# A change to a kernel

A Trainium2 kernel in Tile. Each change is traced through the code before it is run; then its result is given, and at the end why.

## The inputs

From the reference program:

~~~python
D_MODEL = 2048
BATCH = 1
SEQ = 256
DEPTH = 2
N_MIXERS = 2
BLOCK = 128
NEG_INF = -1e30
RMS_EPS = 1e-6
FOX_HEAD_DIM = 64
FOX_HEADS = D_MODEL // FOX_HEAD_DIM
FOX_WIDTH = FOX_HEADS * FOX_HEAD_DIM
FOX_IN = 4 * FOX_WIDTH + FOX_HEADS
SWA_HEAD_DIM = 64
SWA_Q_HEADS = D_MODEL // SWA_HEAD_DIM
SWA_KV_HEADS = SWA_Q_HEADS // 8
SWA_GROUP = SWA_Q_HEADS // SWA_KV_HEADS
SWA_WINDOW = 128
SWA_WIDTH = SWA_Q_HEADS * SWA_HEAD_DIM
SWA_KV_WIDTH = SWA_KV_HEADS * SWA_HEAD_DIM
SWA_IN = 2 * SWA_WIDTH + 2 * SWA_KV_WIDTH
ROPE_THETA = 500000.0
ROT_DIM = SWA_HEAD_DIM // 4
N_FOX_LAYERS = (DEPTH + 1) // 2
N_SWA_LAYERS = DEPTH // 2
kernel_name = "fox_swa_sink_interleaved_gated_hybrid"
_drawn_inputs = setup_inputs
def setup_inputs(seed: int = 0) -> dict:
    key = jax.random.key(seed)
    ks = jax.random.split(key, 10)
    x = jax.random.normal(ks[0], (BATCH, SEQ, D_MODEL), jnp.float32)
    norm_g = 1.0 + 0.02 * jax.random.normal(ks[1], (DEPTH, D_MODEL), jnp.float32)
    fox_w_in = jax.random.normal(ks[2], (N_FOX_LAYERS, D_MODEL, FOX_IN), jnp.float32) * D_MODEL ** -0.5
    fox_b_f = (jnp.linspace(1.0, 6.0, FOX_HEADS, dtype=jnp.float32)[None, :]
               + 0.1 * jax.random.normal(ks[3], (N_FOX_LAYERS, FOX_HEADS), jnp.float32))
    fox_w_out = jax.random.normal(ks[4], (N_FOX_LAYERS, FOX_WIDTH, D_MODEL), jnp.float32) * FOX_WIDTH ** -0.5
    swa_w_in = jax.random.normal(ks[5], (N_SWA_LAYERS, D_MODEL, SWA_IN), jnp.float32) * D_MODEL ** -0.5
    swa_sinks = 0.5 * jax.random.normal(ks[6], (N_SWA_LAYERS, SWA_Q_HEADS), jnp.float32)
    swa_w_out = jax.random.normal(ks[7], (N_SWA_LAYERS, SWA_WIDTH, D_MODEL), jnp.float32) * SWA_WIDTH ** -0.5
    final_g = 1.0 + 0.02 * jax.random.normal(ks[8], (D_MODEL,), jnp.float32)
    return {"x": x, "norm_g": norm_g, "fox_w_in": fox_w_in, "fox_b_f": fox_b_f,
            "fox_w_out": fox_w_out, "swa_w_in": swa_w_in, "swa_sinks": swa_sinks,
            "swa_w_out": swa_w_out, "final_g": final_g}
def setup_inputs(seed=0):
    import zlib
    import numpy as np
    out = dict(_drawn_inputs(seed))
    spreads = {}
    factors = {'norm_g': 6.62, 'swa_sinks': 60.662, 'final_g': 8.166}
    for name, (base, spread) in spreads.items():
        noise = np.random.default_rng([zlib.crc32(name.encode()), seed]).standard_normal(out[name].shape)
        drawn = base * np.exp(spread * noise) if base else spread * noise
        out[name] = __import__('jax').numpy.asarray(drawn.astype(out[name].dtype))
    for name, factor in factors.items():
        out[name] = (out[name] * factor).astype(out[name].dtype)
    return out
~~~

## The kernel

This version passes the check below. Parts that the changes do not touch are left out, as marked.

~~~python
from contextlib import ExitStack
import numpy as np
import concourse.bass as bass
import concourse.tile as tile
from concourse import mybir
from concourse.masks import make_identity
from concourse._compat import with_exitstack
F32 = mybir.dt.float32
F32R = mybir.dt.float32r
AF = mybir.ActivationFunctionType
ALU = mybir.AluOpType
AX = mybir.AxisListType
P = 128
S = 256
D = 2048
KT = D // P
H = 32
HD = 64
KVH = 4
ROT = 16
EPS = 1e-6
HP = 200
WARM = 7
V_PARTS = (1, (1, 1), 1, 2, 2, 3, 3, 2)
QK_PARTS = (1, (1, 1), 1, 2, 2, 4, 4)
NORM0 = 74
FORGET = 8
FORGOT = 22
SINK = 8
BIAS = 14
SCALE_DUE = 8
FOX_DUE = ((21, 51), (51, 82), 111)
FOX_ODD = ((21, 51), (51, 82), 118)
FOX_FIRST = ((58, 94, 14, 32), (75, 109), 125)
FOX_NEXT = ((26, 54), (56, 86), 116)
SWA_DUE = ((35, 64), (52, 80), 90)
SECOND = 10
HALVES = 2
QBUFS = 1
KBUFS = 1
WBUFS = 5
LOOK = WBUFS - 2
NEG = -1e30
LOWEST = -3.4e38
SCALE = HD ** -0.5
@with_exitstack
def trunk(
    ctx: ExitStack,
    tc: tile.TileContext,
    xt_d: bass.AP,
# ... lines 51 to 62 left out
):
    nc = tc.nc
    def mm(*args, **kw):
        tc.keep_in_program_order(nc.tensor.matmul(*args, **kw))
    def transpose(out, in_, ident):
        tc.keep_in_program_order(nc.tensor.transpose(out, in_, ident))
    cpool = ctx.enter_context(tc.tile_pool(name="const", bufs=1))
    g_sb = cpool.tile([P, 3, KT], F32, name="g_sb")
    nc.scalar.dma_start(out=g_sb, in_=g_d)
    big = ctx.enter_context(tc.tile_pool(name="big", bufs=1))
    wpool = ctx.enter_context(tc.tile_pool(name="weights", bufs=WBUFS))
    work = ctx.enter_context(tc.tile_pool(name="work", bufs=2))
    dram = ctx.enter_context(tc.tile_pool(name="dram", bufs=1, space=bass.MemoryType.DRAM))
    ps_acc = ctx.enter_context(tc.tile_pool(name="ps_acc", bufs=2, space=bass.MemoryType.PSUM))
    ps_s = ctx.enter_context(tc.tile_pool(name="ps_s", bufs=1, space=bass.MemoryType.PSUM))
    ps_t = ctx.enter_context(tc.tile_pool(name="ps_t", bufs=2, space=bass.MemoryType.PSUM))
    xs = big.tile([P, KT, 2, S], F32R, name="xs")
    ys = big.tile([P, KT, 2, S], F32R, name="ys")
    xT = big.tile([P, KT, S], F32, name="xT")
    clock = [0]
    due = {}
    def after(steps, fn):
        due.setdefault(clock[0] + max(steps, 1), []).append(fn)
    def tick():
        clock[0] += 1
        for fn in due.pop(clock[0], ()):
            with tc.high_priority(HP):
                fn()
    ones = cpool.tile([P, P], F32, name="ones")
    nc.vector.memset(ones, 1.0)
    warm = ps_s.tile([P, 2, 512], F32, tag="S", name="warm")[:, 0, :]
    for _ in range(WARM):
        mm(warm[:, 0:P], ones, ones, start=True, stop=True)
    def fill_where_not(ap, pattern, base, mult):
        return nc.gpsimd.affine_select(
            out=ap, in_=ap, compare_op=ALU.is_ge, fill=NEG, base=base,
            pattern=pattern, channel_multiplier=mult,
        )
    def inv_rms(sums, name, ps):
        for i, a in enumerate(sums):
            mm(ps[:, 0:S], ones, a, start=i == 0, stop=i == len(sums) - 1)
        v = cpool.tile([P, S], F32, tag="rms_v", name=f"v_{name}")
        nc.vector.tensor_scalar(v, ps[:, 0:S], 1.0 / D, EPS, op0=ALU.mult, op1=ALU.add)
        both = cpool.tile([P, S + 2], F32, tag="rms_r", name=f"r_{name}", bufs=2)
        r = both[:, 0:S]
        nc.scalar.activation(r, v, AF.Ln)
        nc.scalar.activation(r, r, AF.Exp, scale=-0.5)
        t = cpool.tile([P, S], F32, tag="rms_t", name=f"t_{name}")
        nc.vector.scalar_tensor_tensor(out=t, in0=r, scalar=-0.5, in1=r, op0=ALU.mult, op1=ALU.mult)
        nc.vector.tensor_mul(t, t, v)
        nc.vector.scalar_tensor_tensor(out=r, in0=t, scalar=1.5, in1=r, op0=ALU.add, op1=ALU.mult)
        for th in range(2):
            nc.vector.tensor_tensor_reduce(
                out=t[:, 0:P], in0=r[:, th * P : (th + 1) * P], in1=ident, scale=1.0, scalar=0.0,
                op0=ALU.mult, op1=ALU.add, accum_out=both[:, S + th : S + th + 1],
            )
        return both
    def split_x(kt, layer):
        g = g_sb[:, layer, kt : kt + 1]
        nc.scalar.activation(xs[:, kt, 0, :], xT[:, kt, :], AF.Copy, scale=g)
        nc.vector.scalar_tensor_tensor(
            out=xs[:, kt, 1, :], in0=xT[:, kt, :], scalar=g, in1=xs[:, kt, 0, :].bitcast(F32),
            op0=ALU.mult, op1=ALU.subtract,
        )
    class Unit:
        def __init__(self, pieces, kind, consume, n=256, acts=None, halves=True, stages=(), acc=None, apart=None):
            self.kind, self.consume, self.n, self.halves = kind, consume, n, halves
            self.stages, self.acc = stages, acc or (ps_acc, "acc")
            self.apart = apart
            self.acts = xs if acts is None else acts
            self.parts, kt = [], 0
            for src, sizes in pieces:
                off = 0
                for s in sizes:
                    self.parts.append((src, off, sum(sizes), kt, s))
                    off += s
                    kt += s
            assert kt == KT
            self.ps = [None, None]
    loaded = {}
    state = {}
    asked = set()
    def ask(unit, p, eng):
        src, off, total, _, _ = unit.parts[p]
        n = unit.n
        if off == 0 and (unit, p) not in asked:
            asked.add((unit, p))
            given = unit.stages[p] if p < len(unit.stages) else None
            if given is None:
                raw = wpool.tile([P, 1024], F32, tag="wraw", name="wraw", bufs=4)
            else:
                pool, tag, size, bufs = given
                raw = pool.tile([P, size], F32, tag=tag, name="wraw", bufs=bufs)
# ... lines 156 to 165 left out
    def load(unit, p):
        src, off, _, _, s = unit.parts[p]
# ... lines 168 to 170 left out
        w = wpool.tile([P, 2048], F32R, tag="w", name="w")
# ... lines 172 to 178 left out
    def block(unit, p, c):
        _, _, _, kt0, s = unit.parts[p]
        w, a = loaded[unit, p], unit.acts
        if p == 0 and (c == 0 or unit.apart):
            pool, tag, banks = unit.apart if c == 1 else (*unit.acc, 2)
            ps = pool.tile([P, banks, 512], F32, tag=tag, name="acc")
# ... lines 185 to 189 left out
        both, ps = unit.ps[c], unit.ps[c][:, 0:n]
        cs = slice(c * P, (c + 1) * P)
        def operands(i):
            kt = kt0 + i
            if unit.kind == "tok":
                return a[:, kt, 0, cs], a[:, kt, 1, cs], w[:, i]
            return w[:, i, 0, cs], w[:, i, 1, cs], a[:, kt]
        first, last = kt0 == 0, kt0 + s == KT
        ops = [operands(i) for i in range(s)]
        def done():
            if p < len(unit.parts) - 1:
                return
            if unit.apart:
                unit.consume(c, both)
            elif c == 1 and unit.kind == "tok":
                for i in range(2):
                    unit.consume(i, unit.ps[i])
            elif c == 1:
                unit.consume(unit.both)
        def narrow():
            for i, (_, sl, mv) in enumerate(ops):
                mm(ps, sl, mv[:, 0, :], start=False, stop=last and i == s - 1)
                if i % 2:
                    tick()
            done()
        if unit.halves:
            for i, (sh, _, mv) in enumerate(ops):
                mm(both, sh, mv.rearrange("p h n -> p (h n)"), start=first and i == 0, stop=False)
                if i % 2:
                    tick()
# ... lines 220 to 222 left out
        if n == 512:
            for i, (sh, sl, mv) in enumerate(ops):
                mm(ps, sh, mv[:, 0, :], start=first and i == 0, stop=False)
                mm(ps, sh, mv[:, 1, :], start=False, stop=False)
                tick()
                mm(ps, sl, mv[:, 0, :], start=False, stop=last and i == s - 1)
                tick()
        else:
            for i, (sh, sl, mv) in enumerate(ops):
                mm(ps, sh, mv[:, 0, :], start=first and i == 0, stop=False)
                mm(ps, sl, mv[:, 0, :], start=False, stop=False)
            for i, (sh, _, mv) in enumerate(ops):
                mm(ps, sh, mv[:, 1, :], start=False, stop=last and i == s - 1)
                tick()
        done()
        return lambda: None
    def low_half(ps):
        s = work.tile([P, 2, S], F32, tag="half", name="half", bufs=HALVES)
        nc.scalar.copy(s, ps[:, :, S : 2 * S])
        return s
    def each(row):
        return row.unsqueeze(1).to_broadcast([P, 2, S])
    def quarters(src):
        return [(src[q // 2][:, q % 2 * 4 : q % 2 * 4 + 4, :], [4]) for q in range(4)]
    def whole(src, kind, consume, **kw):
        return Unit(quarters(src), kind, consume, **kw)
    def silu(z):
        e = work.tile([P, 2, S], F32, tag="gate_e", name="gate_e", bufs=1)[:, 0 : z.shape[1], :]
        nc.scalar.activation(e, z, AF.Abs)
        nc.scalar.activation(e, e, AF.Exp, scale=-1.0)
        nc.scalar.activation(e, e, AF.Ln, bias=1.0)
        nc.vector.scalar_tensor_tensor(
            out=e, in0=z, scalar=0.0, in1=e, op0=ALU.min, op1=ALU.subtract
        )
        nc.scalar.activation(e, e, AF.Exp)
        nc.vector.tensor_mul(z, z, e)
    def gate_consumer(get_r, group):
        def consume(ps):
            g = group.gt = work.tile([P, 2, S], F32, tag="gt", name="gt", bufs=3)
            nc.vector.tensor_add(g, ps[:, :, 0:S], low_half(ps))
            nc.vector.tensor_mul(g, g, each(get_r()[:, 0:S]))
            silu(g)
        return consume
    BLK = ((slice(0, P), 0), (slice(P, 3 * P), 1))
    def exps(st, nm):
        l = work.tile([P, 2, 2], F32, tag="l", name="l")
        for hh in range(2):
            for rng, qb in BLK:
                nc.scalar.activation(
                    st[:, hh, rng], st[:, hh, rng], AF.Exp,
                    bias=nm[:, qb, hh : hh + 1], accum_out=l[:, qb, hh : hh + 1],
                )
        return l
    def normalise(st, l):
        rl = work.tile([P, 2, 2], F32, tag="rl", name="rl")
        nc.vector.reciprocal(rl, l)
        for hh in range(2):
            for rng, qb in BLK:
                nc.vector.tensor_scalar_mul(st[:, hh, rng], st[:, hh, rng], rl[:, qb, hh : hh + 1])
    def fold(st, l):
        rl = work.tile([P, 2, 2], F32, tag="rl", name="rl")
        nc.vector.reciprocal(rl, l)
        first, second, third = (st[:, :, i * P : (i + 1) * P] for i in range(3))
        for hh in range(2):
            nc.scalar.mul(first[:, hh], first[:, hh], rl[:, 0, hh : hh + 1])
        nc.vector.tensor_add(second, second, third)
        for hh in range(2):
            nc.scalar.mul(second[:, hh], second[:, hh], rl[:, 1, hh : hh + 1])
    TOP, BOTTOM = slice(0, HD), slice(HD, P)
    def stack_q(t):
        q2 = work.tile([P, 2, 2, S], F32R, tag="q2", name="q2", bufs=QBUFS)
        for hh, (w, other) in enumerate(((TOP, BOTTOM), (BOTTOM, TOP))):
            nc.scalar.copy(q2[w, :, hh, :], t[w])
            nc.vector.tensor_sub(q2[other, :, hh, :], t[w], q2[w, :, hh, :].bitcast(F32))
        return [q2[:, j] for j in range(2)]
    class Pair:
        def __init__(self, j, operands, scale, soft, prepare):
            self.j, self.operands, self.scale, self.soft = j, operands, scale, soft
            self.prepare = prepare
        def early(self):
            self.bias = self.prepare()
        def product(self, out, hh, qb, keys):
            q2, kk = self.operands()
            mm(out, q2[:, hh, qb * P : (qb + 1) * P], kk[hh][:, :, 0:keys], start=True, stop=True)
        def reduce(self, high, hh, rng, qb):
            st = self.st[:, hh, rng]
            nc.vector.tensor_tensor_reduce(
                out=st, in0=high, in1=st, scale=self.scale, scalar=LOWEST,
                op0=ALU.add, op1=ALU.max, accum_out=self.mx[:, qb, hh : hh + 1],
            )
        def s(self):
            self.st = work.tile([P, 2, 3 * P], F32, tag="st", name="st")
            self.mx = work.tile([P, 2, 2], F32, tag="mx", name="mx")
            rng, qb = BLK[1]
            ps = ps_s.tile([P, 2, 512], F32, tag="S", name="ps_s")
            for hh in range(2):
                self.product(ps[:, hh], hh, qb, S)
            nc.vector.tensor_add(self.st[:, :, rng], ps[:, :, S:], self.bias[:, :, rng])
            for hh in range(2):
                self.reduce(ps[:, hh, 0:S], hh, rng, qb)
            after(self.second, self.s_first)
        def s_first(self):
            rng, qb = BLK[0]
            ps = ps_s.tile([P, 2, 512], F32, tag="S", name="ps_s")[:, 0, :]
            ps = ps.rearrange("p (h a k) -> p h a k", h=2, k=P)
            for hh in range(2):
                self.product(ps[:, hh], hh, qb, P)
            nc.vector.tensor_add(self.st[:, :, rng], ps[:, :, 1, :], self.bias[:, :, rng])
            for hh in range(2):
                self.reduce(ps[:, hh, 0, :], hh, rng, qb)
            self.soft(self.st, self.mx)
        def t(self, hh, group):
            pt = ps_t.tile([P, 512], F32, tag="T", name="pt")
            for b in range(3):
                transpose(pt[:, b * P : (b + 1) * P], self.st[:, hh, b * P : (b + 1) * P], ident)
            nc.scalar.copy(group.new_pts(self.j, hh)[:, hh, self.j, :], pt[:, 0 : 3 * P])
        def later(self, group, s, t, second=SECOND, bias=BIAS):
            self.second = second
            after(s - bias, self.early)
            after(s, self.s)
            after(t, lambda: self.t(0, group))
            after(t + 4, lambda: self.t(1, group))
    class JointPair(Pair):
        def s(self):
            self.st = work.tile([P, 2, 3 * P], F32, tag="st", name="st")
            self.mx = work.tile([P, 2, 2], F32, tag="mx", name="mx")
            ps = ps_s.tile([P, 2, 512], F32, tag="S", name="ps_s2")
            first = ps[:, :, S:].rearrange("p h (a k) -> p h a k", k=P)
            q2, kk = self.operands()
            for hh in range(2):
                self.product(first[:, hh], hh, 0, P)
            for hh in range(2):
                for part in range(2):
                    mm(
                        ps[:, hh, 0:S], q2[:, hh, P : 2 * P], kk[hh][:, part, :],
                        start=part == 0, stop=part == 1,
                    )
            (rng0, _), (rng1, _) = BLK
            nc.vector.tensor_add(self.st[:, :, rng0], first[:, :, 1, :], self.bias[:, :, rng0])
            for hh in range(2):
                self.reduce(first[:, hh, 0, :], hh, rng0, 0)
            for hh in range(2):
                nc.vector.tensor_tensor_reduce(
                    out=self.st[:, hh, rng1], in0=ps[:, hh, 0:S], in1=self.bias[:, hh, rng1],
                    scale=self.scale, scalar=LOWEST, op0=ALU.add, op1=ALU.max,
                    accum_out=self.mx[:, 1, hh : hh + 1],
                )
            self.soft(self.st, self.mx)
        def later(self, group, s, t):
            after(s, self.s)
            after(t, lambda: self.both_t(group))
        def both_t(self, group):
            pt = ps_t.tile([P, 512], F32, tag="T", name="pt_w")
            pt = pt.rearrange("p (h b k) -> p h b k", h=2, b=2)
            for hh in range(2):
                for b in range(2):
                    transpose(pt[:, hh, b, :], self.st[:, hh, b * P : (b + 1) * P], ident)
            pts = group.new_pts(self.j, 0)[:, :, self.j, :]
            nc.scalar.copy(pts[:, :, 0:P], pt[:, :, 0, :])
            nc.vector.tensor_mul(
                pts[:, :, P:].rearrange("p h (b k) -> p h b k", b=2),
                pt[:, :, 1, :].unsqueeze(2).to_broadcast([P, 2, 2, P]),
                apart.unsqueeze(1).to_broadcast([P, 2, 2, P]),
            )
    class Group:
        pts_home = work, "pts"
        def new_pts(self, j, hh):
            if j == hh == 0:
                pool, tag = self.pts_home
                self.pts = pool.tile([P, 2, 2, 3 * P], F32, tag=tag, name="pts", bufs=1)
            return self.pts
        def attend(self, kt, due, together, same):
            self.kt = kt
            for j, steps in enumerate(due[0:2]):
                self.pair(j).later(self, *steps)
            if together:
                after(due[2], lambda: self.values(together, same))
        def values(self, together, same):
            psys = []
            for G in together:
                psy = ps_t.tile([P, 512], F32, tag="T", name="psy")
                psys.append(psy)
                for js in [slice(0, 2)] if same else [slice(j, j + 1) for j in range(2)]:
                    for hh in range(2):
                        o = psy[hh * HD : (hh + 1) * HD, :].rearrange("p (j n) -> p j n", j=2)[:, js, :]
                        p = G.pts[:, hh, js, :]
                        v = [G.v_of(js.start, b, hh) for b in range(2)]
                        mm(o, v[0], p[:, :, 0:S], start=True, stop=False)
                        mm(o[:, :, P:S], v[1], p[:, :, S : 3 * P], start=False, stop=True)
            for G, psy in zip(together, psys):
                y = G.gt
                out = ys[:, G.kt : G.kt + 2]
                nc.vector.tensor_mul(y, psy.rearrange("p (j n) -> p j n", j=2), y)
                nc.scalar.copy(out[:, :, 0, :], y)
                nc.vector.tensor_sub(out[:, :, 1, :], y, out[:, :, 0, :].bitcast(F32))
    fox_scope = tc.tile_pool(name="fox", bufs=2)
    fox = fox_scope.__enter__()
    r0 = lambda: state["r0"]
    negc_d = dram.tile([H, 3 * P], F32, name="negc_d")
    cq = fox.tile([P, 2, H], F32, name="cq", bufs=1)
    once = fox.tile([P, 2, 3 * P], F32, tag="bc", name="once").rearrange("p a b -> p (a b)")
    ones_row, z, a = (once[0:H, i * S : (i + 1) * S] for i in range(3))
    nc.gpsimd.memset(ones_row, 1.0)
    def forget(zt):
        pt = ps_t.tile([P, 512], F32, tag="T", name="pt_z")
        for th in range(2):
            transpose(pt[0:H, th * P : (th + 1) * P], zt[:, th, :], ident)
        nc.vector.tensor_scalar_add(z, pt[0:H, 0:S], bf_sb)
        nc.scalar.activation(a, z, AF.Abs)
        nc.scalar.activation(a, a, AF.Exp, scale=-1.0)
        nc.scalar.activation(a, a, AF.Ln, bias=1.0)
        nc.vector.scalar_tensor_tensor(out=z, in0=z, scalar=0.0, in1=a, op0=ALU.min, op1=ALU.subtract)
        c = fox.tile([H, S], F32, name="c", bufs=1)
        nc.vector.tensor_tensor_scan(c, ones_row, z, 0.0, op0=ALU.mult, op1=ALU.add)
        nc.vector.tensor_scalar_mul(a, c, -1.0)
        nc.gpsimd.dma_start(out=negc_d[:, 0:P], in_=a[:, 0:P])
        nc.gpsimd.dma_start(out=negc_d[:, P : 3 * P], in_=a)
        def back():
            pt = ps_t.tile([P, 512], F32, tag="T", name="pt_c")
            for th in range(2):
                transpose(pt[:, th * H : (th + 1) * H], c[:, th * P : (th + 1) * P], ident[0:H, 0:H])
            state["forgot"] = True
            nc.vector.tensor_copy(cq, pt[:, 0 : 2 * H].rearrange("p (t h) -> p t h", t=2))
        after(FORGOT, back)
    def scaled(out, ps, scale):
        nc.scalar.activation(out, ps[:, 0:256], AF.Copy, scale=scale)
        nc.vector.scalar_tensor_tensor(
            out=out, in0=ps[:, 256:512], scalar=scale, in1=out, op0=ALU.mult, op1=ALU.add
        )
    class FoxGroup(Group):
        def __init__(self, g):
            self.g = g
        def q(self, ps):
            t = fox.tile([P, 2, S], F32, tag="q", name="q", bufs=1)
            nc.vector.tensor_add(t, ps[:, :, 0:S], low_half(ps))
            nc.vector.tensor_mul(t, t, each(state["r08"][:, 0:S]))
            self.qT = stack_q(t)
        def k(self, ps):
            t = fox.tile([P, 2, S], F32, tag="k", name="k", bufs=1)
            nc.vector.tensor_add(t, ps[:, :, 0:S], low_half(ps))
            nc.vector.tensor_mul(t, t, each(r0()[:, 0:S]))
            kk = self.kT = fox.tile([P, 2, 2, 2, S], F32R, tag="kk", name="kk", bufs=KBUFS)
            for hh, (w, other) in enumerate(((TOP, BOTTOM), (BOTTOM, TOP))):
                nc.scalar.copy(kk[w, :, hh, 0, :], t[w])
                nc.scalar.copy(kk[other, :, hh, 0, :], t[w])
                high = kk[w, :, hh, 0, :].bitcast(F32)
                nc.vector.tensor_sub(kk[w, :, hh, 1, :], t[w], high)
                nc.vector.tensor_sub(kk[other, :, hh, 1, :], t[w], high)
            due = (FOX_FIRST, FOX_NEXT, FOX_DUE, FOX_ODD)[min(self.g, 2 + self.g % 2)] if self.g < 7 else FOX_DUE
            alone = self.g in (0, 7)
            if self.g % 2 and not alone:
                self.pts_home = fox, "pts_odd"
            mates = (self,) if alone else () if self.g % 2 else (groups[self.g - 1], self)
            self.attend(2 * self.g, due, mates, False)
        def v_pair(self, other):
            def consume(c, ps):
                if c == 0:
                    self.vt = fox.tile([P, 2, 512], F32, tag="vg", name="vg", bufs=1)
                    self.vg, other.vg = [None, None], [None, None]
                nc.scalar.mul(self.vt[:, c, :], ps, r0()[:, S + c : S + c + 1])
                self.vg[c], other.vg[c] = (self.vt[:, c, i * 256 : (i + 1) * 256] for i in range(2))
            return consume
        def v(self, c, ps):
            if c == 0:
                self.vt = fox.tile([P, 2, 512], F32, tag="vg", name="vg", bufs=1)
                self.vg = [None, None]
            vg = self.vg[c] = self.vt[:, c, 0:256]
            if self.g > 0:
                scaled(vg, ps, r0()[:, S + c : S + c + 1])
                return
            r = r0()[:, S + c : S + c + 1]
            nc.scalar.mul(self.vt[:, c, 0 : 256 + H], ps[:, 0 : 256 + H], r)
            if c == 1:
                zt = self.vt[:, :, 256 : 256 + H]
                after(FORGET, lambda: forget(zt))
        def pair(self, j):
            h0 = 4 * self.g + 2 * j
            def bias():
                assert "forgot" in state
                bc = fox.tile([P, 2, 3 * P], F32, tag="bc", name="bc")
                nc.gpsimd.dma_start(out=bc, in_=negc_d[h0 : h0 + 2, :].partition_broadcast(P))
                for hh in range(2):
                    diagonal = bc[:, hh, :].rearrange("p (b k) -> p b k", k=P)[:, 0:3:2, :]
                    filled = fill_where_not(diagonal, [[0, 2], [-1, P]], 0, 1)
                if h0 == SINK:
                    with tc.issue_after(filled.ins):
                        nc.gpsimd.dma_start(out=state["sink"], in_=sink_d.partition_broadcast(P))
                return bc
            def soft(st, mx):
                c2 = cq[:, :, h0 : h0 + 2]
                nc.vector.tensor_add(mx, mx, c2)
                nc.vector.tensor_sub(mx, c2, mx)
                normalise(st, exps(st, mx))
            def operands():
                return self.qT[j], (self.kT[:, j, 0], self.kT[:, j, 1])
            return Pair(j, operands, 1.0, soft, bias)
        def v_of(self, j, b, hh):
            return self.vg[b][:, (2 * j + hh) * HD : (2 * j + hh + 1) * HD]
    def cut(source, sizes):
        sizes = [list(n) if isinstance(n, tuple) else [n] for n in sizes]
        ends = np.cumsum([sum(n) for n in sizes]).tolist()
        return [(source(b - sum(n), b), n) for b, n in zip(ends, sizes)]
    units = []
    groups = [FoxGroup(g) for g in range(8)]
    for g, G in enumerate(groups):
# ... lines 528 to 549 left out
        G.units = [uq, uk, ug]
# ... lines 551 to 561 left out
        def consumer(u):
            def consume(ps):
                x = xT[:, 2 * u : 2 * u + 2, :]
                nc.vector.tensor_add(x, low_half(ps), x)
                nc.vector.tensor_add(x, ps[:, :, 0:S], x)
                for c in range(2):
                    done(2 * u + c)
            return consume
        first = [
            whole(src[u], "wgt", consumer(u), acts=ys, acc=(ps_s, "S") if u == 2 else None)
            for u in range(3)
        ]
        return first + [whole(src[u], "wgt", consumer(u), acts=ys) for u in range(3, 8)]
    def square_into(sums, m):
        s = work.tile([P, 2, S], F32, tag="half", name="sq", bufs=HALVES)[:, 0, :]
        nc.scalar.activation(s, xT[:, m, :], AF.Square)
        if m == 0:
            acc = cpool.tile([P, S], F32, tag="ssq", name="acc", bufs=2)
            sums.append(acc)
            nc.gpsimd.tensor_copy(acc, s)
        else:
            nc.gpsimd.tensor_add(sums[0], sums[0], s)
    sums1, sums2 = [], []
    swa = None
    def to_layer1(m):
        split_x(m, 1)
        square_into(sums1, m)
        if m == KT - 1:
            def norm():
                nonlocal swa
                fox_scope.__exit__(None, None, None)
                swa = ctx.enter_context(tc.tile_pool(name="swa", bufs=2))
                state["r1"] = r = inv_rms(
                    sums1, "n1", ps_s.tile([P, 2, 512], F32, tag="S", name="ps_n1")[:, 0, :]
                )
                rope = swa.tile([P, 2, S], F32, name="rope_c", bufs=1)
                nc.sync.dma_start(out=rope, in_=rope_d)
                nc.vector.tensor_mul(rope, rope, r[:, 0:S].unsqueeze(1).to_broadcast([P, 2, S]))
                state["rr"] = rope
                after(20, tail_residual)
            after(19, norm)
    FM = KT - 2
    tail = {}
    def tail_residual():
        pt = ps_t.tile([P, 512], F32, tag="T", name="pt_r")
        for th in range(2):
            for j in range(2):
                o = (2 * th + j) * P
                transpose(pt[:, o : o + P], xT[:, FM + j, th * P : (th + 1) * P], ident)
        tail["x"] = swa.tile([P, 2, 2 * P], F32, name="tail_x", bufs=1)
        nc.scalar.copy(tail["x"], pt.rearrange("p (t f) -> p t f", t=2))
    def to_end(m):
        square_into(sums2, m)
        nc.scalar.mul(xT[:, m, :], xT[:, m, :], g_sb[:, 2, m : m + 1])
        if m == FM - 1:
            tail["g"] = work.tile([P, 2, S], F32, tag="gate_e", name="tail_g", bufs=1)[:, 0, :]
            nc.sync.dma_start(out=tail["g"], in_=tail_g_d.partition_broadcast(P))
            def columns():
                ps = ps_s.tile([P, 2, 512], F32, tag="S", name="ps_cols")[:, 0, :]
                for th in range(2):
                    mm(
                        ps[:, th : th + 1], sums2[0][:, th * P : (th + 1) * P], ones[:, 0:1],
                        start=True, stop=True,
                    )
                tail["ss"] = work.tile([P, 2], F32, tag="mx", name="tail_ss")
                nc.vector.tensor_scalar(
                    tail["ss"], ps[:, 0:2], 1.0 / D, EPS, op0=ALU.mult, op1=ALU.add
                )
            after(16, columns)
    def finish(th, ps):
        t = slice(th * P, (th + 1) * P)
        x = tail["x"][:, th, :]
        nc.vector.tensor_add(x, ps[:, 0 : 2 * P], x)
        rest = work.tile([P, 2, 3 * P], F32, tag="st", name="rest").rearrange("p a b -> p (a b)")
        xg, sq = rest[:, 0:S], rest[:, S : 2 * S]
        ss, v, r, w = (work.tile([P, 1], F32, tag=f"tail{i}", name=f"tail{i}") for i in range(4))
        nc.vector.tensor_tensor_reduce(
            out=sq, in0=x, in1=x, scale=1.0, scalar=0.0, op0=ALU.mult, op1=ALU.add, accum_out=ss
        )
        nc.vector.tensor_scalar(
            v, ss, 1.0 / D, tail["ss"][:, th : th + 1], op0=ALU.mult, op1=ALU.add
        )
        nc.scalar.activation(r, ss, AF.Ln, scale=1.0 / D, bias=tail["ss"][:, th : th + 1])
        nc.scalar.activation(r, r, AF.Exp, scale=-0.5)
        nc.vector.scalar_tensor_tensor(out=w, in0=r, scalar=-0.5, in1=r, op0=ALU.mult, op1=ALU.mult)
        nc.vector.tensor_scalar(w, w, v, 1.5, op0=ALU.mult, op1=ALU.add)
        nc.vector.tensor_mul(r, r, w)
        nc.vector.tensor_mul(xg, x, tail["g"])
        def scale():
            rows = ps_s.tile([P, 2, 512], F32, tag="S", name="rows")[:, 0, :]
            mm(rows[:, 0:P], r.to_broadcast([P, P]), ident, start=True, stop=True)
            nc.scalar.mul(xg, xg, r)
            nc.scalar.dma_start(out=tail_d[th], in_=xg)
            scaled = wpool.tile([P, 2048], F32, tag="w", name="scaled")
            scaled = scaled[:, 0 : FM * P].rearrange("p (m t) -> p m t", t=P)
            m0 = 0
            for i, n in enumerate((2, 4, 4, 4)):
                m1 = m0 + n
                nc.vector.tensor_mul(
                    scaled[:, m0:m1, :], xT[:, m0:m1, t],
                    rows[:, 0:P].unsqueeze(1).to_broadcast([P, n, P]),
                )
                eng = (nc.sync, nc.scalar)[i % 2]
                eng.dma_start(out=out_d[th, :, m0:m1, :], in_=scaled[:, m0:m1, :])
                m0 = m1
        if th == 0:
            after(SCALE_DUE, scale)
        else:
            scale()
    fox_units = units
    first_out = out_units(fox_out_d, to_layer1)
    r1 = lambda: state["r1"]
    hr = ROT // 2
    PARTNER = [i ^ hr if i < ROT else i for i in range(32)]
    def rotate(ps):
        rr = state["rr"]
        t = swa.tile([P, 2, S], F32, tag="rot_t", name="rot_t", bufs=1)
        nc.vector.tensor_add(t, ps[:, :, 0:S], low_half(ps))
        u = swa.tile([P, 2, S], F32, tag="rot", name="rot", bufs=1)
        nc.vector.stream_shuffle(
            u.rearrange("p c s -> p (c s)"), t.rearrange("p c s -> p (c s)"), PARTNER
        )
        nc.vector.tensor_mul(t, t, each(rr[:, 0, :]))
        nc.vector.tensor_mul(u, u, each(rr[:, 1, :]))
        return t, u
    def swa_k(ps):
        kk = state["kk"] = swa.tile([P, KVH, 2, S], F32R, name="kk", bufs=1)
        t, u = rotate(ps)
        for c in range(2):
            ks = work.tile([P, 2, S], F32, tag="gt", name="ks", bufs=3)
            nc.vector.tensor_add(ks[TOP, 0, :], t[TOP, c], u[TOP, c])
            nc.vector.tensor_add(ks[BOTTOM, 1, :], t[BOTTOM, c], u[BOTTOM, c])
            nc.scalar.copy(ks[BOTTOM, 0, :], ks[TOP, 0, :])
            nc.scalar.copy(ks[TOP, 1, :], ks[BOTTOM, 1, :])
            out = kk[:, 2 * c : 2 * c + 2]
            nc.scalar.copy(out[:, :, 0, :], ks)
            nc.vector.tensor_sub(out[:, :, 1, :], ks, out[:, :, 0, :].bitcast(F32))
    def swa_v(c, ps):
        if c == 0:
            state["vs"] = swa.tile([P, 2, 256], F32, name="vs", bufs=1)
        scaled(state["vs"][:, c, :], ps, r1()[:, S + c : S + c + 1])
    class SwaGroup(Group):
        def __init__(self, u):
            self.u = u
        def q(self, ps):
            if self.u % 2:
                self.pts_home = swa, "pts_odd"
            t, u = rotate(ps)
            nc.vector.tensor_add(t, t, u)
            self.qT = stack_q(t)
            self.attend(2 * self.u, SWA_DUE, (self.other, self) if self.u % 2 else (), True)
        def pair(self, j):
            h0 = 4 * self.u + 2 * j
            kv = self.u // 2
            def soft(st, mx):
                sk = sink[:, h0 : h0 + 2].unsqueeze(1).to_broadcast([P, 2, 2])
                nc.vector.tensor_tensor(out=mx, in0=mx, in1=sk, op=ALU.max)
                nc.vector.tensor_scalar_mul(mx, mx, -1.0)
                es = work.tile([P, 2, 2], F32, tag="es", name="es")
                nc.vector.tensor_add(es, mx, sk)
                nc.scalar.activation(es, es, AF.Exp)
                l = exps(st, mx)
                nc.vector.tensor_add(l, l, es)
                fold(st, l)
            def operands():
                kk = state["kk"][:, kv]
                return self.qT[j], (kk, kk)
            pair = JointPair(j, operands, SCALE, soft, None)
            pair.bias = smask.unsqueeze(1).to_broadcast([P, 2, 3 * P])
            return pair
        def v_of(self, j, b, hh):
            kv = self.u // 2
            return state["vs"][:, b, kv * HD : (kv + 1) * HD]
    swa_units = [whole(swa_in_d[8], "wgt", swa_k), whole(swa_in_d[9], "tok", swa_v)]
    swa_groups = [SwaGroup(u) for u in range(8)]
    for u, G in enumerate(swa_groups):
        G.other = swa_groups[u - u % 2]
        swa_units.append(whole(swa_in_d[u], "wgt", G.q))
        swa_units.append(whole(swa_in_d[10 + u], "wgt", gate_consumer(r1, G)))
    last_out = out_units(swa_out_d, to_end)
    last_out[7] = whole(
        swa_out_d[7], "tok", finish, acts=ys, halves=False, apart=(ps_acc, "acc", 2)
    )
    XP = [(0, 1), (1, 3), (3, 4), (4, 6), (6, 8), (8, 12), (12, 16)]
    PLAN = (
# ... lines 747 to 749 left out
    def load_x(q):
        a, b = XP[q]
        eng = nc.scalar if q == 1 else nc.sync
        eng.dma_start(out=xT[:, a:b, :], in_=xt_d[:, a:b, :])
    ssq0 = work.tile([P, 2, S], F32, tag="gate_e", name="ssq0", bufs=1)
    def square_x(j):
        x2 = xT[:, 2 * j : 2 * j + 2, :]
        if j == 0:
            nc.scalar.activation(ssq0, x2, AF.Square)
            return
        sq = work.tile([P, 2, S], F32, tag="gt", name="sq", bufs=3)
        nc.scalar.activation(sq, x2, AF.Square)
        nc.vector.tensor_add(ssq0, ssq0, sq)
        if j == 7:
            nc.vector.tensor_add(ssq0[:, 0, :], ssq0[:, 0, :], ssq0[:, 1, :])
    def norm0():
        state["r0"] = r = inv_rms(
            [ssq0[:, 0, :]], "n0", ps_t.tile([P, 512], F32, tag="T", name="ps_n0")
        )
        r08 = cpool.tile([P, S], F32, name="r08")
        nc.vector.tensor_scalar_mul(r08, r[:, 0:S], SCALE)
        state["r08"] = r08
    def in_turn(units):
        return [(u, p) for u in units for p in range(len(u.parts))]
    def out_stream(units):
        early = [(u, p) for u in units[0:3] for p in range(3)] + [(u, 3) for u in units[0:3]]
        return early + in_turn(units[3:])
# ... lines 777 to 784 left out
    def fetch(upto):
        while fetched[0] < min(upto, len(stream)):
            load(*stream[fetched[0]])
            fetched[0] += 1
    nc.scalar.preload_act_table_set("natural_log_exp_and_others")
    after(NORM0, norm0)
    for what, n in ((step[0], int(step[1:])) for step in PLAN.split()):
        if what == "x":
# ... lines 793 to 795 left out
        elif what == "l":
            with tc.issue_after(state["split"].ins):
                split_x(n, 0)
        elif what == "q":
            with tc.issue_after(state["split"].ins):
                square_x(n)
        else:
            fetch(n)
    bf_sb = cpool.tile([H, 1], F32, name="bf_sb")
    nc.gpsimd.dma_start(out=bf_sb, in_=bf_d)
    ident = cpool.tile([P, P], F32, name="ident")
    make_identity(nc, ident)
    smask = cpool.tile([P, 3 * P], F32, name="smask")
    nc.gpsimd.memset(smask, 0.0)
    fill_where_not(smask[:, 0:P], [[-1, P]], 0, 1)
    fill_where_not(smask[:, P : 2 * P], [[1, P]], -1, -1)
    fill_where_not(smask[:, 2 * P : 3 * P], [[-1, P]], 0, 1)
    apart = cpool.tile([P, 2, P], F32, name="apart")
    nc.gpsimd.memset(apart, 1.0)
    for b, (base, pattern, mult) in enumerate(((-1, -1, 1), (0, 1, -1))):
        nc.gpsimd.affine_select(
            out=apart[:, b, :], in_=apart[:, b, :], compare_op=ALU.is_ge, fill=0.0, base=base,
            pattern=[[pattern, P]], channel_multiplier=mult,
        )
    sink = cpool.tile([P, H], F32, name="sink")
    state["sink"] = sink
    paired = fox_units[fox_units.index(groups[2].units[0]):] + first_out[3:] + last_out[3:7]
    paired += swa_units
    paired = {u for u in paired if u.halves}
    prev, held = None, []
    for i, (u, p) in enumerate(stream):
        if u in paired:
            if p % 2 == 0:
                if prev is not None:
                    block(*prev, 1)()
                    prev = None
                fetch(i + WBUFS)
            held += [block(u, p, c) for c in range(2)]
            if p % 2:
                for k, narrow in enumerate(held):
                    narrow()
                    if k == 1:
                        fetch(i + WBUFS)
                held = []
            continue
        fetch(i + 1 + LOOK)
        if u is last_out[7]:
            if p == 0 and prev is not None:
                block(*prev, 1)()
            block(u, p, 0)()
            continue
        block(u, p, 0)()
        if prev is not None:
            block(*prev, 1)()
        prev = (u, p)
    for p in range(len(last_out[7].parts)):
        block(last_out[7], p, 1)()
def _units(w, n, per):
    k, cols = w.shape
    w = w.reshape(k // P // per, per, P, cols // n, n)
    return np.ascontiguousarray(w.transpose(3, 0, 2, 1, 4))
def _rope():
    half = ROT // 2
    inv = (np.float32(500000.0) ** (-np.arange(half, dtype=np.float32) / np.float32(half))).astype(np.float32)
    ang = inv[:, None] * np.arange(S, dtype=np.float32)[None, :]
    cos, sin = np.cos(ang), np.sin(ang)
    t = np.zeros((2, 2, HD, S), np.float32)
    t[0] = 1.0
    t[0, :, :half], t[0, :, half:ROT] = cos, cos
    t[1, :, :half], t[1, :, half:ROT] = -sin, sin
    return np.ascontiguousarray(t.reshape(2, P, S).transpose(1, 0, 2))
def _layout(x, norm_g, fox_w_in, fox_b_f, fox_w_out, swa_w_in, swa_sinks, swa_w_out, final_g):
# ... lines 868 to 871 left out
    xt = x[0].T.reshape(KT, P, S).transpose(1, 0, 2)
    g = np.concatenate([norm_g, final_g[None]], 0).reshape(3, KT, P).transpose(2, 0, 1)
    fox = _units(win[:, : 4 * D], 256, 8)
    vf = np.concatenate([win[:, 2 * D : 2 * D + 256], win[:, 4 * D :]], 1).reshape(KT, P, 256 + H)
# ... lines 876 to 888 left out
def kernel(**inputs):
# ... lines 890 to 895 left out
    for name, a in _layout(**inputs).items():
        arrays[f"in_{name}_dram"] = a
        args.append(nc.dram_tensor(f"in_{name}_dram", a.shape, _mybir.dt.from_np(a.dtype), kind="ExternalInput").ap())
    for i, shape in enumerate(((2, P, KT - 2, P), (2, P, 2 * P))):
        args.append(nc.dram_tensor(f"out_{i}_dram", shape, F32, kind="ExternalOutput").ap())
# ... lines 901 to 907 left out
~~~

## The check

Each version is built for the chip and then run in the instruction-level simulator with its race detector on. The run must end, and the outputs must be finite and agree with the reference within bounds. A version can fail by a data race, a semaphore race, a deadlock, NaN or inf, wrong values, a read of memory that it has not written, or a refusal by the build. The simulator fills memory that was never written with NaN and refuses most reads of bytes that still belong to an earlier tile. Tile gives a tile its slot at its first write; tiles of one tag take their slots in the order in which the code first writes them, while other ready work may be reordered; a deadlock over slots is found when the kernel is built. The race detector takes semaphore waits and drains, with what follows from them, as order. Queue order serves between TensorE's matmuls and transposes, except in the row-tile case below; on another engine it does not order a compute instruction's write after an earlier compute instruction's read, whatever the distance. It also counts as data races, when nothing orders them, two engines on one PSUM bank and 32-partition quadrant, reads included; two matmuls from different row tiles of one tiling mode into one bank and quadrant; and two Pool instructions in which different Q7 cores both read or both write the same 16 partitions, the cores being counted from each operand's start partition. A wait on an engine's compute instruction covers its earlier compute instructions. Most reads of SBUF or PSUM bytes last written under another tensor's name are refused, padding included.

## Change 1, to the kernel above

~~~diff
--- before.py
+++ after.py
@@ -279,15 +279,12 @@
         for hh in range(2):
             for rng, qb in BLK:
                 nc.vector.tensor_scalar_mul(st[:, hh, rng], st[:, hh, rng], rl[:, qb, hh : hh + 1])
-    def fold(st, l):
+    def normalise_rows(st, l):
         rl = work.tile([P, 2, 2], F32, tag="rl", name="rl")
         nc.vector.reciprocal(rl, l)
-        first, second, third = (st[:, :, i * P : (i + 1) * P] for i in range(3))
         for hh in range(2):
-            nc.scalar.mul(first[:, hh], first[:, hh], rl[:, 0, hh : hh + 1])
-        nc.vector.tensor_add(second, second, third)
-        for hh in range(2):
-            nc.scalar.mul(second[:, hh], second[:, hh], rl[:, 1, hh : hh + 1])
+            for rng, qb in BLK:
+                nc.scalar.mul(st[:, hh, rng], st[:, hh, rng], rl[:, qb, hh : hh + 1])
     TOP, BOTTOM = slice(0, HD), slice(HD, P)
     def stack_q(t):
         q2 = work.tile([P, 2, 2, S], F32R, tag="q2", name="q2", bufs=QBUFS)
@@ -372,17 +369,9 @@
             after(s, self.s)
             after(t, lambda: self.both_t(group))
         def both_t(self, group):
-            pt = ps_t.tile([P, 512], F32, tag="T", name="pt_w")
-            pt = pt.rearrange("p (h b k) -> p h b k", h=2, b=2)
-            for hh in range(2):
-                for b in range(2):
-                    transpose(pt[:, hh, b, :], self.st[:, hh, b * P : (b + 1) * P], ident)
-            pts = group.new_pts(self.j, 0)[:, :, self.j, :]
-            nc.scalar.copy(pts[:, :, 0:P], pt[:, :, 0, :])
-            nc.vector.tensor_mul(
-                pts[:, :, P:].rearrange("p h (b k) -> p h b k", b=2),
-                pt[:, :, 1, :].unsqueeze(2).to_broadcast([P, 2, 2, P]),
-                apart.unsqueeze(1).to_broadcast([P, 2, 2, P]),
+            turned = group.new_pts(self.j, 0)[:, group.u % 2 * 2 + self.j]
+            nc.vector.transpose(
+                turned.rearrange("p h k -> p (h k)"), self.st.rearrange("p h k -> p (h k)")
             )
     class Group:
         pts_home = work, "pts"
@@ -410,11 +399,12 @@
                         mm(o, v[0], p[:, :, 0:S], start=True, stop=False)
                         mm(o[:, :, P:S], v[1], p[:, :, S : 3 * P], start=False, stop=True)
             for G, psy in zip(together, psys):
-                y = G.gt
-                out = ys[:, G.kt : G.kt + 2]
-                nc.vector.tensor_mul(y, psy.rearrange("p (j n) -> p j n", j=2), y)
-                nc.scalar.copy(out[:, :, 0, :], y)
-                nc.vector.tensor_sub(out[:, :, 1, :], y, out[:, :, 0, :].bitcast(F32))
+                nc.vector.tensor_mul(G.gt, psy.rearrange("p (j n) -> p j n", j=2), G.gt)
+                self.spread(G)
+        def spread(self, G):
+            y, out = G.gt, ys[:, G.kt : G.kt + 2]
+            nc.scalar.copy(out[:, :, 0, :], y)
+            nc.vector.tensor_sub(out[:, :, 1, :], y, out[:, :, 0, :].bitcast(F32))
     fox_scope = tc.tile_pool(name="fox", bufs=2)
     fox = fox_scope.__enter__()
     r0 = lambda: state["r0"]
@@ -700,12 +690,17 @@
         if c == 0:
             state["vs"] = swa.tile([P, 2, 256], F32, name="vs", bufs=1)
         scaled(state["vs"][:, c, :], ps, r1()[:, S + c : S + c + 1])
+        if c == 1:
+            nc.gpsimd.dma_start(out=vs_d.rearrange("(c p) n -> p c n", c=2), in_=state["vs"])
+            vr = state["vr"] = swa.tile([P, 2 * NB, 256], F32, name="vr", bufs=1)
+            for a in range(NB):
+                nc.gpsimd.dma_start(out=vr[a * B : (a + 1) * B], in_=vs_d.rearrange("(k i) n -> i k n", i=B))
+    B, NB = 32, P // 32
+    vs_d = dram.tile([S, 256], F32, name="vs_d")
     class SwaGroup(Group):
         def __init__(self, u):
             self.u = u
         def q(self, ps):
-            if self.u % 2:
-                self.pts_home = swa, "pts_odd"
             t, u = rotate(ps)
             nc.vector.tensor_add(t, t, u)
             self.qT = stack_q(t)
@@ -722,16 +717,51 @@
                 nc.scalar.activation(es, es, AF.Exp)
                 l = exps(st, mx)
                 nc.vector.tensor_add(l, l, es)
-                fold(st, l)
+                normalise_rows(st, l)
             def operands():
                 kk = state["kk"][:, kv]
                 return self.qT[j], (kk, kk)
             pair = JointPair(j, operands, SCALE, soft, None)
             pair.bias = smask.unsqueeze(1).to_broadcast([P, 2, 3 * P])
             return pair
-        def v_of(self, j, b, hh):
+        def new_pts(self, j, hh):
+            if j == self.u % 2 == 0:
+                self.pts = swa.tile([P, 4, 2, 3 * P], F32, tag="turned", name="turned", bufs=1)
+            return self.other.pts
+        def values(self, together, same):
             kv = self.u // 2
-            return state["vs"][:, b, kv * HD : (kv + 1) * HD]
+            turned, vr = self.other.pts, state["vr"]
+            pair = ps_s.tile([P, 2, 512], F32, tag="S", name="psy_s")
+            banks = [pair[:, 0], pair[:, 1]] + [ps_t.tile([P, 512], F32, tag="T", name="psy") for _ in range(2)]
+            wanted = [
+                [[(0, k) for k in range(a + 1)], [(1, k) for k in range(a, NB + a + 1)]] for a in range(NB)
+            ]
+            wanted = [
+                [(qb, k, k == ks[0][1], k == ks[-1][1]) for ks in two for qb, k in ks] for two in wanted
+            ]
+            for i in range(max(map(len, wanted))):
+                for a in range(NB):
+                    if i >= len(wanted[a]):
+                        continue
+                    qb, k, first, last = wanted[a][i]
+                    rows = slice(a * B, (a + 1) * B)
+                    for hh in range(2):
+                        out = banks[a][hh * HD : (hh + 1) * HD, 0 : 2 * S]
+                        out = out[:, 0 : 8 * B].rearrange("p (n b i) -> p n b i", n=4, b=2)[:, :, qb, :]
+                        o = qb * P + k * B
+                        mm(
+                            out, vr[rows, k, kv * HD : (kv + 1) * HD], turned[rows, :, hh, o : o + B],
+                            start=first, stop=last, skip_group_check=True, tile_position=(a * B, hh * HD),
+                        )
+            for g, G in enumerate(together):
+                y = G.gt.rearrange("p j (b a i) -> p a (j b) i", b=2, a=NB)
+                mine = slice(g * 4 * B, (g + 1) * 4 * B)
+                both = pair[:, :, mine].rearrange("p a (m i) -> p a m i", i=B)
+                nc.vector.tensor_mul(y[:, 0:2], both, y[:, 0:2])
+                for a in range(2, NB):
+                    one = banks[a][:, mine].rearrange("p (m i) -> p m i", i=B)
+                    nc.vector.tensor_mul(y[:, a], one, y[:, a])
+                self.spread(G)
     swa_units = [whole(swa_in_d[8], "wgt", swa_k), whole(swa_in_d[9], "tok", swa_v)]
     swa_groups = [SwaGroup(u) for u in range(8)]
     for u, G in enumerate(swa_groups):
@@ -810,13 +840,6 @@
     fill_where_not(smask[:, 0:P], [[-1, P]], 0, 1)
     fill_where_not(smask[:, P : 2 * P], [[1, P]], -1, -1)
     fill_where_not(smask[:, 2 * P : 3 * P], [[-1, P]], 0, 1)
-    apart = cpool.tile([P, 2, P], F32, name="apart")
-    nc.gpsimd.memset(apart, 1.0)
-    for b, (base, pattern, mult) in enumerate(((-1, -1, 1), (0, 1, -1))):
-        nc.gpsimd.affine_select(
-            out=apart[:, b, :], in_=apart[:, b, :], compare_op=ALU.is_ge, fill=0.0, base=base,
-            pattern=[[pattern, P]], channel_multiplier=mult,
-        )
     sink = cpool.tile([P, H], F32, name="sink")
     state["sink"] = sink
     paired = fox_units[fox_units.index(groups[2].units[0]):] + first_out[3:] + last_out[3:7]
~~~

### Trace

1. Hunks in order.
   - `fold` becomes `normalise_rows`: four `nc.scalar.mul` on `st`, with tag `rl`.
   - `both_t` drops its PSUM tag "T" tile and the PE transposes; one `nc.vector.transpose` goes from `st` to `turned`.
   - `values` in `Group` has its tail moved into `spread`.
   - `swa_v` gains a DRAM round trip through `vs_d` into `vr` [P, 8, 256].
   - `pts_odd` of the swa pool goes; `turned` [P, 4, 2, 384] comes, with `bufs=1`.
   - `SwaGroup.values` is new: one tag "S" tile (two banks), two tag "T" tiles, and matmuls at `tile_position=(a*B, hh*HD)`.
   - `apart` is removed from const.

2. Does the block transpose give the right operand? The Trainium skill's VectorE page says the transpose acts on independent 32×32 blocks. So `turned[32a+i, 32m+j] = st[32a+j, 32m+i]`: partition i is a key within key block m, and column j is a query of query block a. For `qb` 0 the columns are `k*32`, k 0..3; for `qb` 1 they are `128+k*32`, k 0..7. `vr[32a+i, k, n] = vs_d[32k+i, n]` for each of four a. Keys match on both operands. This closes.

3. Are the right key blocks taken? For a=0: `qb` 0 has k=0; `qb` 1 has k=0..4. For a=2: k=0..2, then 2..6. For a=3: k=0..3, then 3..7. Query 128+32a+j sees keys 32a+j+1 to 128+32a+j, which lie in blocks a..a+4; smask zeroes the rest. The maximum k is 7, inside `vr`'s 8. This closes.

4. Do row tiles meet in a bank, or do `start` flags spoil sums? Row tile a writes only `banks[a]`, which is `pair[:,0]`, `pair[:,1]` or one of two T tiles, so four banks are used. hh 0 and 1 take partitions 0–63 and 64–127, which are different quadrants. In one bank and quadrant `qb` 0 finishes before `qb` 1's `start=first` clears bits; the clear leaves data. Columns are `n*64+b*32+i`, 256 in all. The read takes `g*128..` of that, and `y` is `p a (j b) i`, with j stride 256 and b stride 128, so they merge. Shapes are [P,2,4,32] on both sides. Values are right.

5. Slots of `turned`: u even, j=0 opens it, and three more transposes fill indices 1, 2, 3 through `group.u % 2 * 2 + self.j`. A swa unit is four parts of two blocks of four ticks, 32 ticks in all, so q of group u+2 comes 128 ticks after q of u. Values of the pair run at q(u+1)+90, which is q(u)+154; the next tile's first transpose is at q(u)+128+64=192. The single slot suffices.

6. SBUF space: does the swa pool still fit? Bytes per partition, other pools first.
   - big: xs 32768, ys 32768, xT 16384 = 81920.
   - weights: w 5×8192 = 40960, wraw 4×4096 = 16384, total 57344.
   - work: gate_e 2048, half 4096, gt 6144, q2 4096, st 6144, pts 6144 = 28672. The small tags (l, rl, mx, es, tail0–3), two slots each and counted at 32 bytes a slot, add 512, total 29184.
   - const without `apart`: g 192, ones 512, rms_v 1024, rms_r 2064, rms_t 1024, r08 1024, ssq 2048, bf 32, ident 512, smask 1536, sink 128 = 10096.
   These four give 178544.

7. The swa pool after the change: rope_c, tail_x, rot_t, rot, vs at 2048 each = 10240; kk [P,4,2,256] = 8192; `turned` 4·2·384·4 = 12288; `vr` 8·256·4 = 8192. Sum 38912. The total is 178544+38912 = 217456. The Trainium skill's SBUF page gives 224 KiB less 16 KiB of descriptor scratch, about 208 KiB = 212992. The excess is 4464 bytes.

8. Does that disagree with the passing code? Before, swa held 10240+8192+6144 = 24576, and with `apart` (1024) the total was 204144. The fox phase held bc 6144, cq 256, q 2048, k 2048, kk 8192, vg 4096, c 1024, pts_odd 6144 = 29952, total 209520. Both lie under 212992, so the count is consistent with a pass. Does the fox exit help more? `fox_scope.__exit__` is already counted, since swa reuses that room. Does `pts` in work disappear? No: the fox groups still open it through `pts_home = work, "pts"`, and work stays open to the end. Lines 156 to 165 could use other staging homes for raw weights; with the printed tags that could only add. The suspicion stands.

9. PSUM tag "S" has one slot. `out_units` gives unit 2 `acc=(ps_s, "S")`, and this holds for `last_out` as well. Can the last `values` still get the slot? With q7 ending at T, gate7 ends at T+32. `out_stream` runs parts 0..2 of units 0..2 first. Unit 2's part 0, c=0 comes after 6+5=11 blocks, 44 ticks, at T+76. `SWA_DUE` puts values at T+90. Part 3 of unit 0 starts after 17 blocks, at T+100.

10. So `last_out[2]`'s accumulator takes S at T+76 and is released only after its part 3, which reads `ys` 12..15. `ys` 14 and 15 are written by that `values` call through `spread`, whose first matmul waits for S. PE order is fixed by `keep_in_program_order`. That is a cycle over slots, unless the stream lines left out (777 to 784) put other work between. The old code took only T tiles here.

11. Remaining places. The `vr` DMAs write 32 partitions each from `vs_d`, whose dependency is tracked on tiles. `nc.scalar.mul` with a [P,1] scale is legal. All 768 columns of each `turned` slice are written before any read. GpSimd touches no PSUM.

12. Weighing: arithmetic, masks and bank use hold. Two faults remain, both met at build. The space excess of 4464 bytes arises when the swa pool gets its room, before the last group's slot cycle could be reached, and no schedule avoids it. The cycle on S is second. If the usable limit were somewhat higher than the page states, the cycle would be the failure instead. The forecast is a refusal for lack of SBUF space.

Verdict before the run: the build refuses it (chance of passing: 4 in 100).

### Result

The version was refused by the build.

~~~text
ValueError: Not enough space for pool "swa" with 38 kb per partition, max_allocated=0 in MemoryType.SB. There was 33.4375 kb per partition left
  Pool allocated at kernel.py:583
  line 925, in kernel: trunk(tc, *args)
~~~

## Trying a fix

Steps 6 to 8 found it: `swa` asks 38 kb, their 38912 bytes, against 33.4375 kb, or 34240; 4672 must go. Work's idle `pts` slot can hold `rope_c`, `vs` and `tail_x`. Step 10's cycle on tag "S" is mended too, by an earlier `SWA_DUE`.

~~~diff
--- before.py
+++ after.py
@@ -34,5 +34,5 @@
 FOX_FIRST = ((58, 94, 14, 32), (75, 109), 125)
 FOX_NEXT = ((26, 54), (56, 86), 116)
-SWA_DUE = ((35, 64), (52, 80), 90)
+SWA_DUE = ((35, 64), (52, 70), 74)
 SECOND = 10
 HALVES = 2
@@ -585,5 +585,6 @@
                     sums1, "n1", ps_s.tile([P, 2, 512], F32, tag="S", name="ps_n1")[:, 0, :]
                 )
-                rope = swa.tile([P, 2, S], F32, name="rope_c", bufs=1)
+                state["spare"] = work.tile([P, 3, 2, S], F32, tag="pts", name="spare", bufs=1)
+                rope = state["spare"][:, 0]
                 nc.sync.dma_start(out=rope, in_=rope_d)
                 nc.vector.tensor_mul(rope, rope, r[:, 0:S].unsqueeze(1).to_broadcast([P, 2, S]))
@@ -599,5 +600,5 @@
                 o = (2 * th + j) * P
                 transpose(pt[:, o : o + P], xT[:, FM + j, th * P : (th + 1) * P], ident)
-        tail["x"] = swa.tile([P, 2, 2 * P], F32, name="tail_x", bufs=1)
+        tail["x"] = state["spare"][:, 2]
         nc.scalar.copy(tail["x"], pt.rearrange("p (t f) -> p t f", t=2))
     def to_end(m):
@@ -689,5 +690,5 @@
     def swa_v(c, ps):
         if c == 0:
-            state["vs"] = swa.tile([P, 2, 256], F32, name="vs", bufs=1)
+            state["vs"] = state["spare"][:, 1]
         scaled(state["vs"][:, c, :], ps, r1()[:, S + c : S + c + 1])
         if c == 1:
~~~

The swa pool falls to 32768 bytes, under 34240, and work stays the same size, since three 2048-byte parts equal one 6144-byte `pts` tile. No swa group opens `pts` any more. Values at T+74 precede the accumulator of `last_out[2]` at T+76, so the slot on S is freed first. The risks are the left-out stream order, and the row-tiled matmuls and `vr` DMAs, which no run has reached yet. Chance of passing: 72 in 100.

The patched version passed the check.

The run confirms that the swa pool now fits and that the version passes; it was not run on a chip. The patch cures the shortage and keeps the change whole. The new `SWA_DUE` places the second turn and `values` earlier in program order for all swa groups, leaving fewer ticks after the scores. "Step 10's cycle on tag "S" is mended too" is a guess at the left-out stream lines, and no run tested that hunk alone.

## Why change 1 failed

A pool's room is reserved in full when it is opened, beside the full size of the pools still open, so no schedule of its tiles can help. The rule comes from the message, the sizes from the code. Before the change the swa pool held 24576 bytes and fitted. The change drops `pts_odd`, 6144, and adds 20480, a growth of 14336, while removing `apart` frees only 1024. The slot `pts` in `work` stayed reserved though swa groups no longer used it.

On a chip. The build refuses this version, so no program exists and nothing reaches a chip.

The trace in hindsight. The forecast was right. Step 7 decided it: its pool sum is the message's 38 kb exactly. Its excess of "4464 bytes", which step 12 repeats, is false; the message gives 4672, 208 bytes more. The two `rms_r` slots, counted at 1032 bytes each although a slot is padded to a multiple of 32 bytes, account for 48 of them; the message does not say where the rest lie. Step 8's comparison with the old pools holds. Steps 9 and 10, the slot cycle on tag "S" with `last_out[2]`, rest partly on the left-out stream lines. The refusal came before that point, and the patched version also moved `SWA_DUE`, so its pass does not show whether the cycle was there. The runs settle the space doubt only.

To carry over. When a change adds tiles to a pool that is opened beside pools still open, add up that pool at its full slot sizes and compare the growth with the room left; an existing slot that is large enough and no longer used can take new tiles.
